# A change to a kernel

A Trainium2 kernel in Tile. Each change is traced through the code before it is run; then its result is given, and at the end why.

## The inputs

From the reference program:

~~~python
D_MODEL = 1024
BATCH = 1
SEQ = 4096
DEPTH = 2
DEC_BATCH = 8
DEC_SEQ = 16
PAST_LEN = 2048
CHUNK = 64
N_A_LAYERS = DEPTH // 2
N_B_LAYERS = DEPTH - N_A_LAYERS
D_RNN = D_MODEL
N_RG_BLOCKS = 4
RG_BLOCK = D_RNN // N_RG_BLOCKS
CONV_WIDTH = 4
RG_C = 8.0
N_HEADS = 16
HEAD_DIM = 64
N_KV_HEADS = 2
GROUP = N_HEADS // N_KV_HEADS
WINDOW = 128
WIN_CHUNKS = WINDOW // CHUNK
EPS = 1e-6
kernel_name = "yoco_rglru_swa_sink_stream_step"
_drawn_inputs = setup_inputs
def setup_inputs(seed: int = 0) -> dict:
    key = jax.random.key(seed)
    ks = iter(jax.random.split(key, 32))
    nrm = lambda shape, scale: jax.random.normal(next(ks), shape, jnp.float32) * scale
    f32 = jnp.float32
    kv_len = min(WINDOW, PAST_LEN)
    u = jax.random.uniform(next(ks), (N_A_LAYERS, D_RNN), f32, 0.9, 0.999)
    a_base = u ** (1.0 / RG_C)
    a_lambda = jnp.log(a_base) - jnp.log1p(-a_base)
    return {
        "x_prompt": nrm((BATCH, SEQ, D_MODEL), 1.0),
        "x_sample": nrm((DEC_BATCH, DEC_SEQ, D_MODEL), 1.0),
        "cache_k": nrm((DEC_BATCH, kv_len, N_KV_HEADS, HEAD_DIM), 1.0),
        "cache_v": nrm((DEC_BATCH, kv_len, N_KV_HEADS, HEAD_DIM), 1.0),
        "state_conv": nrm((N_A_LAYERS, DEC_BATCH, CONV_WIDTH - 1, D_RNN), 1.0),
        "state_rglru": nrm((N_A_LAYERS, DEC_BATCH, D_RNN), 0.5),
        "a_norm": 1.0 + nrm((N_A_LAYERS, D_MODEL), 0.02),
        "a_w_in": nrm((N_A_LAYERS, D_MODEL, 2 * D_RNN), D_MODEL ** -0.5),
        "a_conv_w": nrm((N_A_LAYERS, CONV_WIDTH, D_RNN), CONV_WIDTH ** -0.5),
        "a_conv_b": nrm((N_A_LAYERS, D_RNN), 0.02),
        "a_gate_a_w": nrm((N_A_LAYERS, N_RG_BLOCKS, RG_BLOCK, RG_BLOCK), RG_BLOCK ** -0.5),
        "a_gate_a_b": nrm((N_A_LAYERS, D_RNN), 0.02),
        "a_gate_x_w": nrm((N_A_LAYERS, N_RG_BLOCKS, RG_BLOCK, RG_BLOCK), RG_BLOCK ** -0.5),
        "a_gate_x_b": nrm((N_A_LAYERS, D_RNN), 0.02),
        "a_lambda": a_lambda,
        "a_w_out": nrm((N_A_LAYERS, D_RNN, D_MODEL), D_RNN ** -0.5),
        "kv_norm": 1.0 + nrm((D_MODEL,), 0.02),
        "w_kv": nrm((D_MODEL, 2 * N_KV_HEADS * HEAD_DIM), D_MODEL ** -0.5),
        "k_norm": 1.0 + nrm((HEAD_DIM,), 0.02),
        "b_norm": 1.0 + nrm((N_B_LAYERS, D_MODEL), 0.02),
        "b_w_in": nrm((N_B_LAYERS, D_MODEL, 2 * N_HEADS * HEAD_DIM), D_MODEL ** -0.5),
        "q_norm": 1.0 + nrm((N_B_LAYERS, HEAD_DIM), 0.02),
        "sinks": nrm((N_B_LAYERS, N_HEADS), 0.5),
        "b_w_out": nrm((N_B_LAYERS, N_HEADS * HEAD_DIM, D_MODEL), (N_HEADS * HEAD_DIM) ** -0.5),
    }
def setup_inputs(seed=0):
    import zlib
    import numpy as np
    out = dict(_drawn_inputs(seed))
    spreads = {}
    factors = {'a_norm': 2.806,
     'a_gate_a_b': 8.0,
     'a_gate_x_b': 7.769,
     'kv_norm': 2.813,
     'k_norm': 2.894,
     'b_norm': 8.0,
     'q_norm': 8.0,
     'sinks': 34.256}
    for name, (base, spread) in spreads.items():
        noise = np.random.default_rng([zlib.crc32(name.encode()), seed]).standard_normal(out[name].shape)
        drawn = base * np.exp(spread * noise) if base else spread * noise
        out[name] = __import__('jax').numpy.asarray(drawn.astype(out[name].dtype))
    for name, factor in factors.items():
        out[name] = (out[name] * factor).astype(out[name].dtype)
    return out
~~~

## The kernel

This version passes the check below. Parts that the changes do not touch are left out, as marked.

~~~python
from contextlib import ExitStack
import concourse.bass as bass
import concourse.tile as tile
from concourse import mybir
from concourse.masks import make_identity
from concourse._compat import with_exitstack
F16 = mybir.dt.float16
BF16 = mybir.dt.bfloat16
F32 = mybir.dt.float32
U32 = mybir.dt.uint32
I32 = mybir.dt.int32
AF = mybir.ActivationFunctionType
OP = mybir.AluOpType
AX = mybir.AxisListType.X
PSUM = bass.MemoryType.PSUM
DRAM = bass.MemoryType.DRAM
P = 128
KT = 8
NB = 256
NS = 128
EPS = 1e-6
XS = 64.0
V_AN, V_CW, V_CB, V_BA, V_BX, V_LAM, V_KN, V_BN, V_QN = 0, 1, 5, 6, 7, 8, 9, 10, 11
OGS = 2.0 ** -39 * (1 - 2.0 ** -9)
PASSES = ((0, 0), (0, 1), (1, 0))
class Env:
    def col(self):
        self.ncol = getattr(self, "ncol", 0) + 1
        return self.cols[:, self.ncol - 1:self.ncol]
def after(e, i):
    return e.tc.issue_after(getattr(i, "ins", i))
def bc(ap, n):
    return ap.unsqueeze(2).to_broadcast([ap.shape[0], ap.shape[1], n])
def pow2_floor(e, m, div, lo, tag):
    nc = e.nc
    p = e.sm.tile(list(m.shape), F32, name="p2" + tag)
    nc.vector.tensor_scalar(p, m, 1.0 / div, lo, op0=OP.mult, op1=OP.max)
    nc.vector.tensor_scalar(p.bitcast(U32), p.bitcast(U32), 0x7F800000, None, op0=OP.bitwise_and)
    return p
def rsqrt(e, v, scale, eps, tag):
    nc = e.nc
    w = list(v.shape)
    x = e.sm.tile(w, F32, name="rx" + tag)
    y = e.sm.tile(w, F32, name="ry" + tag)
    t = e.sm.tile(w, F32, name="rt" + tag)
    if isinstance(eps, float):
        nc.vector.tensor_scalar(x, v, scale, eps, op0=OP.mult, op1=OP.add)
    else:
        nc.vector.scalar_tensor_tensor(x, v, scale, eps, op0=OP.mult, op1=OP.add)
    nc.vector.tensor_scalar(t.bitcast(U32), x.bitcast(U32), 1, None, op0=OP.logical_shift_right)
    nc.vector.tensor_scalar(y.bitcast(I32), t.bitcast(I32), -1.0, float(0x5F3759DF), op0=OP.mult, op1=OP.add)
    nc.vector.tensor_scalar(x, x, -0.5, None, op0=OP.mult)
    for _ in range(3):
# ... lines 54 to 57 left out
def absmax_rows(e, mx, fac, tag):
    m1 = e.sm.tile([P, 1], F32, name="m1" + tag)
    e.nc.vector.tensor_tensor_reduce(mx, mx, fac, scale=1.0, scalar=2.0 ** -100, op0=OP.mult, op1=OP.max, accum_out=m1)
# ... lines 61 to 63 left out
    ps = e.ps_s.tile([P, 512], F32, name=e.t_pss)[:, :P]
    nc.tensor.matmul(ps, m1.to_broadcast([P, P]), e.ident, start=True, stop=True)
    m2 = e.sm.tile([P, 1], F32, name="m2" + tag)
    nc.vector.tensor_reduce(m2, ps, axis=AX, op=OP.max)
# ... lines 68 to 75 left out
class Prep:
# ... lines 77 to 91 left out
    def largest(self, pieces):
        e = self.e
        for i, (k, c0, c1) in enumerate(self.ranges):
# ... lines 95 to 100 left out
    def rest(self, ends):
        if isinstance(ends, list):
            for k, t in enumerate(ends):
# ... lines 104 to 115 left out
    def finish(self):
# ... lines 117 to 125 left out
        for i, (k, c0, c1) in enumerate(self.ranges[self.pool:], self.pool):
            r = self.raw[k][:, c0:c1]
            nc.gpsimd.tensor_tensor(r, r, gs[:, i:i + 1].to_broadcast([P, c1 - c0]), op=OP.mult)
        for i, (k, c0, c1) in enumerate(self.ranges):
            f, r = w[:, k].bitcast(F16), self.raw[k][:, c0:c1]
            hi, lo = f[:, c0:c1], f[:, wid + c0:wid + c1]
            if i < self.pool:
                nc.scalar.activation(hi, r, AF.Copy, scale=gs[:, i:i + 1])
                self.ready = nc.vector.scalar_tensor_tensor(lo, r, gs[:, i:i + 1], hi, op0=OP.mult, op1=OP.subtract)
            else:
                nc.scalar.activation(hi, r, AF.Copy)
                nc.gpsimd.tensor_tensor(lo, r, hi, op=OP.subtract)
        return s_, si
def part(w, k, a, c0, c1):
    n = w.shape[-1]
    return w[:, k].bitcast(F16)[:, a * n + c0:a * n + c1]
def prep_slot(e, slot, src, fac, facabs, ends, wid=512, pool=6, act=()):
    w = e.wp.tile([P, KT, wid], F32, name=f"w{slot}")
    p = Prep(e, w, src, [(k, 0, wid) for k in range(KT)], ends, pool, act)
    return p.factors(fac, facabs) if ends is not None else p
def rstd_of(e, a, b, out):
    nc = e.nc
    w = list(out.shape)
    x, y, t = (e.sm.tile(w, F32, name=f"r{c}n{w[1]}", bufs=2 if w[1] < 4 else 1) for c in "xyt")
    if b is None:
        nc.vector.tensor_scalar(x, a, 1024 * EPS, None, op0=OP.add)
    else:
        nc.vector.scalar_tensor_tensor(x, a, 1024 * EPS, b, op0=OP.add, op1=OP.add)
    nc.vector.tensor_scalar(t.bitcast(U32), x.bitcast(U32), 1, None, op0=OP.logical_shift_right)
    nc.vector.tensor_scalar(y.bitcast(I32), t.bitcast(I32), -1.0, float(0x5F3759DF + (11 << 23)), op0=OP.mult, op1=OP.add)
    nc.vector.tensor_scalar(x, x, -0.5 * 2.0 ** -22, None, op0=OP.mult)
    for i in range(3):
        nc.vector.tensor_tensor(t, y, y, op=OP.mult)
        nc.vector.tensor_tensor(t, t, x, op=OP.mult)
        last = nc.vector.scalar_tensor_tensor(out if i == 2 else y, t, 1.5, y, op0=OP.add, op1=OP.mult)
    return last
def pair_rows(e, x, r, hi, lo):
    e.nc.scalar.activation(hi, x, AF.Copy, scale=r)
    e.nc.vector.scalar_tensor_tensor(lo, x, r, hi, op0=OP.mult, op1=OP.subtract)
def squares(e, x, out):
    junk = e.tmp.tile([P, 512], BF16, name="junk", bufs=1)
    e.nc.scalar.activation(junk, x, AF.Square, accum_out=out)
def mm3(e, ps, w, x, ks, every=None):
    nc = e.nc
    for i, k in enumerate(ks):
        for j, (a, b) in enumerate(PASSES):
            nc.tensor.matmul(ps, w(k, a), x(k, b), start=(i == 0 and j == 0), stop=(i == len(ks) - 1 and j == 2))
        if (i + 1) % (every or (2 if ps.shape[-1] > NB else 4)) == 0:
            yield
# ... lines 175 to 180 stand in the diff
        f()
    for g in gens:
        for _ in g:
            i += 1
            for f in sides.get(i, ()):
                f()
    return i
def dyn_scale(e, mx, tag):
    nc = e.nc
    with e.tc.high_priority():
        s, p = inv_scale(e, absmax_rows(e, mx, e.one8[:, 0:mx.shape[1]], tag), 13, tag)
    si = e.sm.tile([P, 1], F32, name="di" + tag)
    nc.vector.tensor_scalar(si, p, 2.0 ** -13 / XS, None, op0=OP.mult)
    return s, si
def a_weights_head(e):
    nc = e.nc
    v = e.vec
    work = e.tmp.tile([P, 2, NB], F32, name="tr", bufs=1).rearrange("p a b -> p (a b)")
    t, z, z2, acc = (work[:, KT * i:KT * i + KT] for i in range(4))
    lam = v[:, V_LAM]
    nc.scalar.activation(t, lam, AF.Abs)
    nc.scalar.activation(t, t, AF.Exp, scale=-1.0)
    nc.vector.tensor_scalar(z, t, 2.0, None, op0=OP.add)
    nc.vector.reciprocal(z, z)
    nc.vector.tensor_tensor(z, z, t, op=OP.mult)
    nc.vector.tensor_tensor(z2, z, z, op=OP.mult)
    nc.vector.tensor_scalar(acc, z2, 1.0 / 21, 1.0 / 19, op0=OP.mult, op1=OP.add)
    for d in (17, 15, 13, 11, 9, 7, 5, 3, 1):
        nc.vector.tensor_tensor(acc, acc, z2, op=OP.mult)
        nc.vector.tensor_scalar(acc, acc, 1.0 / d, None, op0=OP.add)
    nc.vector.tensor_tensor(acc, acc, z, op=OP.mult)
    nc.vector.tensor_scalar(t, lam, 0.0, None, op0=OP.min)
    nc.vector.scalar_tensor_tensor(t, acc, -2.0, t, op0=OP.mult, op1=OP.add)
    e.clh = e.keep.tile([P, KT], F32, name="clh")
    e.nclh = e.keep.tile([P, KT], F32, name="nclh")
    nc.vector.tensor_scalar(e.clh, t, 4.0, None, op0=OP.mult)
    nc.vector.tensor_scalar(e.nclh, t, -4.0, None, op0=OP.mult)
    e.hb = e.keep.tile([P, 2, KT], F32, name="hb")
    nc.vector.tensor_scalar(e.hb, v[:, V_BA:V_BX + 1], 0.5, None, op0=OP.mult)
    e.acw = e.keep.tile([P, KT], F32, name="acw")
    nc.vector.tensor_tensor(e.acw, e.vabs[:, V_CW], e.vabs[:, V_CW + 1], op=OP.add)
    for k in (2, 3):
        nc.vector.tensor_tensor(e.acw, e.acw, e.vabs[:, V_CW + k], op=OP.add)
    e.sstate = e.keep.tile([P, NB], F32, name="sstate")
    sc = e.sstate[:, 0:192].rearrange("p (j b t) -> p j b t", j=KT, b=8)
    nc.sync.dma_start(sc, e.ins["state_conv"])
    e.sconv = sc
# ... lines 228 to 287 left out
def a_pair_gates(e, p):
    nc = e.nc
    _, gi = e.prep[p][1].finish()
# ... lines 291 to 299 left out
class BlockA:
# ... lines 301 to 307 left out
    def load(self):
        e = self.e
        self.x = [e.tmp.tile([P, 1024], F32, name="xt", bufs=2) for _ in range(self.n // P)]
        for st, x in enumerate(self.x):
            e.load(x, self.src[st])
    def rstd(self):
# ... lines 314 to 317 left out
        for st, x in enumerate(self.x):
# ... lines 319 to 322 left out
    def norm(self):
        e, nc = self.e, self.e.nc
        self.xn = e.tmp.tile([P, 2, KT, NB], F16, name="xn", bufs=2)
        for st, x in enumerate(self.x):
            hi, lo = self.xp[st], e.tmp.tile([P, 1024], F16, name="xp", bufs=3)
            pair_rows(e, x, self.r[:, st:st + 1], hi, lo)
            for a, t in enumerate((hi, lo)):
                self.turned = nc.sync.dma_start_transpose(out=self.xn[:, a, :, st * P:(st + 1) * P], in_=t)
        self.mx = e.sm.tile([P, 4], F32, name="amax")
    def proj(self, p, half, mid=None):
        e, n = self.e, self.n
        W = e.wA[p]
        ps = e.ps_m.tile([P, 2, NB], F32, name="pm")[:, :, :n]
        for t in range(2):
# ... lines 337 to 339 left out
            run(mm3(e, ps[:, t], lambda k, a: part(W, k, a, c * P, c * P + P), lambda k, b: self.xn[:, b, k, :n],
                range(KT)))
        return ps
    def conv(self, p, mid=None):
        e, n, nc = self.e, self.n, self.e.nc
        if p == 0 and self.sample:
            hg = [e.tmp.tile([P, 512], F32, name="bw").rearrange("p (b c) -> p b c", b=4) for _ in range(2)]
# ... lines 347 to 380 left out
    def silu(self, p, mid=None):
# ... lines 382 to 384 left out
        act = nc.scalar.activation(v, pg, AF.Tanh, scale=e.sgate[p])
        e.anchor = nc.vector.scalar_tensor_tensor(v, v, 1.0, pg, op0=OP.add, op1=OP.mult), act
        self.st[p].append(v)
    def gates(self, p):
# ... lines 389 to 393 left out
        for w_, ps in enumerate((pr, pi)):
# ... lines 395 to 400 left out
        for t in range(2):
            j = 2 * p + t
            nc.scalar.activation(tr[:, t], pr[:, t], AF.Tanh, bias=e.hb[:, 0, j:j + 1], scale=e.sga[p])
            nc.scalar.activation(ti[:, t], pi[:, t], AF.Tanh, bias=e.hb[:, 1, j:j + 1], scale=e.sga[p])
            nc.scalar.activation(th[:, t], tr[:, t], AF.Tanh, bias=e.nclh[:, j:j + 1], scale=e.nclh[:, j:j + 1])
            nc.scalar.activation(a[:, t], tr[:, t], AF.Exp, bias=e.clh[:, j:j + 1], scale=e.clh[:, j:j + 1])
# ... lines 407 to 436 left out
    def split(self):
# ... lines 438 to 443 left out
        self.hl = h
        pair = lambda p, x: h[:, x, 2 * p:2 * p + 2, :n]
        for p in range(4):
            src = self.hg[p]
            hi, lo = (pair(p, x) for x in range(2))
            nc.scalar.activation(hi, src, AF.Copy, scale=s)
# ... lines 450 to 453 left out
    def out(self, u, each=False):
        e, nc, h = self.e, self.e.nc, self.hl
        st, o = divmod(u, 2)
        if st * P >= self.n:
            return
        ps = e.ps_m.tile([P, 512], F32, name="pm")
        W = e.wO[o]
        run(mm3(e, ps, lambda k, a: h[:, a, k, st * P:(st + 1) * P], lambda k, b: part(W, k, b, 0, 512), range(KT)))
        x = e.tmp.tile([P, 512], F32, name=e.t_res, bufs=e.b_res)
        with after(e, e.turned):
            e.load(x, self.src[st, :, 512 * o:512 * o + 512])
        dve = nc.vector.scalar_tensor_tensor(x, ps, self.inv[:, o:o + 1], x, op0=OP.mult, op1=OP.add)
        e.anchor = dve, e.anchor[1]
        e.store(e.x1[self.bi][st, :, 512 * o:512 * o + 512], x)
        if not u:
            self.ss1 = e.sm.tile([P, 2, 2], F32, name="ss1")
        squares(e, x, self.ss1[:, o, st:st + 1])
        self.xo.append((u, x))
        if u == 2 * self.n // P - 1 or (o and each):
            self.norm_out()
# ... lines 474 to 489 left out
def layer_a(e):
    bs = BlockA(e, -1)
    blocks = [BlockA(e, i) for i in range(e.nblk)]
    b0 = blocks[0]
    bs.load()
# ... lines 495 to 499 left out
    with e.tc.high_priority():
        bs.rstd()
        bs.norm()
    a_pair_load(e, 0)
    b0.load()
    a_weights_head(e)
    a_pair_in(e, 0)
    b0.rstd()
    b0.norm()
    with after(e, bs.turned):
        a_pair_gload(e, 0)
        a_pair_load(e, 1)
        a_pair_gload(e, 1)
    a_pair_gin(e, 0)
    for p in range(4):
        bs.conv(p)
        bs.silu(p)
        if p == 3:
            blocks[1].norm()
        if p:
            a_pair_gates(e, p)
        def mid():
            if p == 0:
                a_pair_gates(e, p)
            if p < 3:
                a_pair_in(e, p + 1)
        b0.conv(p, mid)
        if p < 3:
            with after(e, e.prep[p + 1][0].ready), after(e, b0.turned):
                if p < 2:
                    a_pair_load(e, p + 2)
                    a_pair_gload(e, p + 2)
                a_pair_gin(e, p + 1)
        if p:
            b0.gates(p - 1)
        b0.silu(p)
        if p == 0:
            blocks[1].load()
        elif p == 2:
            blocks[1].rstd()
        bs.gates(p)
    e.store(e.outs["s_conv"], e.sconv)
    e.store(e.outs["s_h"], e.sh0)
    e.turned = b0.turned
    with after(e, e.turned):
        a_out_load(e)
    prev = b0
    wb = b_weights(e)
    for i in range(1, e.nblk):
# ... lines 549 to 563 stand in the diff
            load_xn(e, -1, e.xs)
        b.conv(0, step)
        step()
        b.silu(0)
        if last:
            e.wQ.append(b_fetch(e, "q0", 0))
        step()
        prev.gates(3)
        if nxt:
            nxt.load()
            nxt.rstd()
        step()
# ... lines 576 to 588 stand in the diff
        step()
        if first:
            a_out_finish(e)
        if last:
            e.wG.append(b_fetch(e, "g0", 2))
        b.gates(1)
        step()
        if last:
            e.wKV = b_fetch(e, "kv", "4a")
        if first:
            bs.split()
            b.conv(3)
            b.silu(3)
            prev.split()
            for o in range(2):
                bs.out(o)
            for o in range(4):
                prev.out(o)
            b.gates(2)
            cache_load(e)
        else:
            b.conv(3, step)
            step()
# ... lines 612 to 617 stand in the diff
            step()
            if last:
                e.wG.append(b_fetch(e, "g1", 3))
                break
            b.gates(2)
            step()
            if i == 3:
                cache_max(e)
        prev = b
    b.gates(2)
    prev.out(1, True)
    b.gates(3)
    return prev, b
def cache_load(e):
    nc = e.nc
    mx = e.sm.tile([P, 3], F32, name="mxc", bufs=1)
    for i in range(3):
        t = e.tmp.tile([P, 1024], F32, name="xt", bufs=2)
        if i < 2:
            e.load(t.rearrange("p (b k) -> p b k", b=4), e.ins["cache_kT"][:, 4 * i:4 * i + 4])
        else:
            e.load(t.rearrange("p (b d) -> p b d", b=8), e.ins["cache_vT"])
        nc.vector.tensor_reduce(mx[:, i:i + 1], t, axis=AX, op=OP.max, apply_absolute_value=True)
    e.gqc, e.mk, e.mv = e.col(), e.col(), e.col()
    nc.vector.tensor_scalar(e.gqc, e.vec[:, V_QN, 0:1], 0.125, None, op0=OP.mult)
    gqa = e.sm.tile([P, 1], F32, name="gqa", bufs=1)
    nc.scalar.activation(gqa, e.gqc, AF.Abs)
    e.mc = [absmax_rows(e, mx[:, 0:2], gqa.to_broadcast([P, 2]), "c"), absmax_rows(e, mx[:, 2:3], e.one8[:, 0:1], "c")]
def cache_max(e):
    for c, m in zip((e.mk, e.mv), e.mc):
        e.nc.vector.tensor_scalar(c, absmax_all(e, m, "c"), 1.0 / XS, None, op0=OP.mult)
def b_eps(e, s, cols):
    nc = e.nc
    t = e.sm.tile([P, 1], F32, name="epst")
    nc.vector.tensor_scalar(t, s, XS, None, op0=OP.mult)
    nc.vector.tensor_tensor(t, t, t, op=OP.mult)
    nc.vector.tensor_scalar(t, t, EPS, None, op0=OP.mult)
    nc.vector.tensor_copy(cols, t.to_broadcast(list(cols.shape)))
def b_group(e, name, src, fac, facabs):
    nc = e.nc
    wid = src.shape[2]
    dst = e.dram.tile([P, KT, wid], F32, name=name)
    def piece(k):
        t = e.tmp.tile([P, 512], F32, name="bw")[:, :wid]
        e.load(t, src[:, k])
        return t
    mx = e.sm.tile([P, KT], F32, name="mx8", bufs=3)
    t = piece(0)
# ... lines 666 to 672 stand in the diff
    while not e.scale_ok:
        yield
    s, p = inv_scale(e, m1, 10, "w")
    gs = e.sm.tile([P, KT], F32, name="gs8")
    nc.vector.tensor_scalar(gs, fac, s, None, op0=OP.mult)
    s_, si = e.col(), e.col()
    nc.vector.tensor_copy(s_, s)
    nc.vector.tensor_scalar(si, p, 2.0 ** -10 / XS, None, op0=OP.mult)
    for k in range(KT):
        yield
        w = e.tmp.tile([P, 512], F32, name="bp", bufs=1)[:, :wid]
        hi, lo = (w.bitcast(F16)[:, a * wid:a * wid + wid] for a in range(2))
        nc.scalar.activation(hi, t, AF.Copy, scale=gs[:, k:k + 1])
        nc.vector.scalar_tensor_tensor(lo, t, gs[:, k:k + 1], hi, op0=OP.mult, op1=OP.subtract)
        yield
        e.store(dst[:, k], w)
        if k + 1 < KT:
            t = piece(k + 1)
    yield dst, s_, si
def b_quad(e, name, src, fac, facabs):
    nc = e.nc
    dst = e.dram.tile([8, P, 4, 512], F32, name=name)
    tile2 = lambda: e.tmp.tile([P, 512], F32, name="bw")
    def piece(i):
        t = tile2()
        e.load(t, src[i // KT][:, i % KT])
        return t
    mx = [e.sm.tile([P, KT], F32, name="mx8", bufs=3) for _ in range(2)]
    t = piece(0)
# ... lines 702 to 708 stand in the diff
    nc.vector.tensor_tensor(m1, m1, m2, op=OP.max)
    yield
    while not e.scale_ok:
        yield
    s, p = inv_scale(e, m1, 10, "w")
    gs = e.sm.tile([P, KT], F32, name="gs8")
    nc.vector.tensor_scalar(gs, fac, s, None, op0=OP.mult)
    s_, si = e.col(), e.col()
    nc.vector.tensor_copy(s_, s)
    nc.vector.tensor_scalar(si, p, 2.0 ** -10 / XS, None, op0=OP.mult)
    add = nc.gpsimd.tensor_tensor
    def pair(t, k, c, blocks):
        w = e.tmp.tile([P, 512], F32, name="bp", bufs=1).bitcast(F16).rearrange("p (a n) -> p a n", a=2)
        nc.scalar.activation(w[:, 0], t, AF.Copy)
        nc.vector.tensor_tensor(w[:, 1], t, w[:, 0], op=OP.subtract)
        for h, i in enumerate(blocks):
            d = dst[i].bitcast(F16)[:, k].rearrange("p (a n) -> p a n", a=2)
            e.store(d[:, :, 256 * c:256 * c + 256], w[:, :, 256 * h:256 * h + 256])
    for k in range(4):
        for c in range(2):
            xy = []
            for r in range(2):
                t = tile2()
                for o in range(2):
                    e.load(t[:, 256 * o:256 * o + 256], src[o][:, k + 4 * r, 256 * c:256 * c + 256])
                xy.append(t)
            yield
            for r, t in enumerate(xy):
                g = gs[:, k + 4 * r:k + 4 * r + 1].to_broadcast([P, 512])
                nc.gpsimd.tensor_tensor(t, t, g, op=OP.mult)
            x, y = xy
            pair(x, k, c, (0, 7))
            yield
            pair(y, k, c, (1, 6))
            yield
            (b11, b12), (b21, b22) = ((t[:, 0:256], t[:, 256:512]) for t in xy)
            add(b11, b12, b11, op=OP.subtract)
            add(b12, b22, b12, op=OP.subtract)
            add(b22, b22, b11, op=OP.subtract)
            add(b21, b21, b22, op=OP.subtract)
            pair(x, k, c, (4, 3))
            yield
            pair(y, k, c, (5, 2))
            yield
    yield dst, s_, si
class Ring:
    def __init__(self, e, slots, blocks, total):
        self.e, self.blocks, self.total, self.n = e, blocks, total, 0
        self.places = [w[:, 4 * h:4 * h + 4] for w in slots for h in range(2)]
        for i in (2, 3):
            self.load(i)
    def load(self, i):
        if i < self.total:
            self.e.load(self.places[i % 4], self.blocks[i % 7])
    def block(self):
        return self.places[self.n % 4]
    def next(self):
        self.n += 1
        self.load(self.n + 3)
PRODUCTS = ("xA11", "wA12", "xS2", "zS3", "xS1", "zA22", "xS4")
def strassen(e, A, x, inv, done):
    nc = e.nc
    mac = lambda t, ps: nc.vector.scalar_tensor_tensor(t, ps, inv, t, op0=OP.mult, op1=OP.add)
    banks = {}
    for i, (b, name) in enumerate((p[0], p[1:]) for p in PRODUCTS):
# ... lines 774 to 780 stand in the diff
                                 stop=k == 3 and j == 2,
                                 skip_group_check=True)
            if k == 1:
                yield
        e.ring.next()
        if i == 0:
            mac(x[0][0], ps)
        elif i == 1:
            mac(x[0][0], ps)
            done(0, 0)
        elif i == 2:
            u = e.big.tile([P, 1024], F32, name="xs")[:, 0:512]
            nc.scalar.activation(u, ps, AF.Copy, scale=inv)
            nc.gpsimd.tensor_tensor(x[1][0], x[1][0], u, op=OP.add)
        elif i == 3:
            mac(x[1][1], ps)
        elif i == 4:
            mac(x[1][1], ps)
            done(1, 1)
        elif i == 5:
            mac(x[1][0], ps)
            done(1, 0)
        else:
            mac(x[0][1], ps)
            done(0, 1)
        yield
def b_weights(e):
    nc = e.nc
    e.wb = {}
    e.eps = e.keep.tile([P, 18], F32, name="epsqk")
    e.rf = e.keep.tile([P, KT], F32, name="rfo")
    e.bsg, e.sob = [], []
    e.ukv = e.col()
    def group(name, *a):
        for r in b_group(e, name, *a):
            if r is None:
                yield
        e.wb[name] = r[0]
        return r[1:]
    kn, bn = ((e.vec[:, v], e.vabs[:, v]) for v in (V_KN, V_BN))
    s, si = yield from group("kv", e.ins["w_kv"], *kn)
    nc.vector.tensor_scalar(e.ukv, si, 1.0 / XS, None, op0=OP.mult)
    b_eps(e, s, e.eps[:, 16:18])
    for g in range(2):
        s, si = yield from group(f"q{g}", e.ins["b_q"][g], *bn)
        b_eps(e, s, e.eps[:, 8 * g:8 * g + 8])
    for g in range(2):
        s, si = yield from group(f"g{g}", e.ins["b_gate"][g], *bn)
        t = e.col()
        nc.vector.tensor_scalar(t, si, 0.5 / XS, None, op0=OP.mult)
        e.bsg.append(t)
        nc.vector.tensor_scalar(e.rf[:, 4 * g:4 * g + 4], e.one8[:, 0:4], t, None, op0=OP.mult)
    for r in b_quad(e, "o", e.ins["b_w_out"], e.rf, e.rf):
        if r is None:
            yield
    e.wb["o"] = r[0]
    e.sob = [r[2], r[2]]
def b_fetch(e, name, slot):
    src = e.wb[name]
    w = e.wp.tile(list(src.shape), F32, name=f"w{slot}")
    for k in range(0, KT, 4):
        e.load(w[:, k:k + 4], src[:, k:k + 4])
    return w
def b_fetch_quad(e, name, o, slot):
    w = e.wp.tile([P, KT, 512], F32, name=f"w{slot}")
    for h, i in enumerate(((0, 1), (7, 6))[o]):
        e.load(w[:, 4 * h:4 * h + 4], e.wb[name][i])
    return w
def b_consts(e):
    nc = e.nc
    store = e.cst
    used = [0]
    def k(shape):
        n, a = 1, used[0]
        for d in shape[1:]:
            n *= d
# ... lines 857 to 914 left out
class BlockB:
    def __init__(self, e, bi, before=None):
# ... lines 917 to 919 left out
        self.V, self.Q, self.PT, self.hl, self.hs = {}, {}, {}, None, None
        self.kT = e.tmp.tile([P, 4, 384], F16, name="kT")
        self.ss, self.kf, self.qf = {}, {}, []
        self.before, self.after = before, None
# ... lines 924 to 939 left out
    def kv(self, st):
        e, nc = self.e, self.e.nc
        ps = e.ps_m.tile([P, 512], F32, name="pm")[:, :256]
        x = self.lhs(st)
        yield from mm3(e, ps, lambda k, b: x(k, b), lambda k, a: part(e.wKV, k, a, 0, 256), range(KT))
# ... lines 945 to 948 left out
        nc.scalar.activation(vt[:, 0], ps[:, 128:256], AF.Copy, scale=sc)
        nc.vector.scalar_tensor_tensor(vt[:, 1], ps[:, 128:256], sc, vt[:, 0], op0=OP.mult, op1=OP.subtract)
        if self.sample or self.last(st):
# ... lines 952 to 967 left out
    def last(self, st):
        return not self.sample and self.bi == self.e.nblk - 1 and st == 1
    def q(self, st, g):
        e, nc = self.e, self.e.nc
        ps = e.ps_m.tile([P, 512], F32, name="pm")
        x = self.lhs(st)
        yield from mm3(e, ps, lambda k, b: x(k, b), lambda k, a: part(e.wQ[g], k, a, 0, 512), range(KT))
# ... lines 975 to 982 left out
    def qk_norm(self, st):
# ... lines 984 to 988 left out
        if self.sample or self.last(st):
# ... lines 990 to 1024 left out
    def gate(self, p):
        e, n, nc = self.e, self.n, self.e.nc
        if p == 0:
            self.sg = e.big.tile([P, KT, NB], F32, name="hg")
        W = e.wG[p // 2]
        ps = e.ps_m.tile([P, 2, NB], F32, name="pm")[:, :, :n]
        for t in range(2):
            c = (p % 2) * 2 + t
            yield from mm3(e, ps[:, t], lambda k, a: part(W, k, a, c * P, c * P + P), lambda k, b: self.xn[:, k // 4, b, k % 4, :n],
                range(KT))
        sg = self.sg[:, 2 * p:2 * p + 2, :n]
        nc.scalar.activation(sg, ps, AF.Tanh, scale=e.bsg[p // 2])
        nc.vector.scalar_tensor_tensor(sg, sg, 1.0, ps, op0=OP.add, op1=OP.mult)
    def scores(self, st, c):
# ... lines 1039 to 1045 left out
        for g in range(2):
# ... lines 1047 to 1050 left out
            for j2 in (0, 2):
# ... lines 1052 to 1057 left out
                for y in range(2):
                    j = j2 + y
                    h = 4 * g + j
                    nc.vector.tensor_tensor_reduce(s_[:, y, lo:192], ps[:, y, lo:192], e.bias[:, lo:],
                                                   scale=e.nsf[:, h:h + 1], scalar=e.nsink[:, h:h + 1], op0=OP.add,
                                                   op1=OP.min, accum_out=negm[:, j:j + 1])
                    nc.scalar.activation(s_[:, y, lo:192], s_[:, y, lo:192], AF.Exp, bias=negm[:, j:j + 1], scale=-1.0,
                                         accum_out=den[:, j:j + 1])
                    ss.append(s_[:, y])
                if j2 == 0:
                    yield
# ... lines 1069 to 1072 left out
            for j in range(4):
                hi = ph[:, j, hi0:hi0 + 192]
                nc.scalar.activation(hi[:, lo:], ss[j][:, lo:192], AF.Copy, scale=ri[:, j:j + 1])
# ... lines 1076 to 1083 left out
            yield
    def values(self, st, c):
# ... lines 1086 to 1096 left out
        for i, (b, V) in enumerate(prods):
# ... lines 1098 to 1102 left out
    def split(self, q0, q1):
        e, nc = self.e, self.e.nc
        if self.hl is None:
            self.hl = e.big.tile([P, 4, 2, 4, P], F16, name="hghl")
        st, q = divmod(q0, P)
        q = slice(q, q + q1 - q0)
        def pair(hl, src):
            nc.scalar.activation(hl[:, :, 0, :, q], src, AF.Copy)
            for i in range(src.shape[1]):
                nc.gpsimd.tensor_tensor(hl[:, i, 1, :, q], src[:, i], hl[:, i, 0, :, q], op=OP.subtract)
        sg = self.sg.rearrange("p (h k) t -> p h k t", h=2)
        if st == 0:
            pair(self.hl[:, 0:2], sg[:, :, :, q])
            return
        if self.hs is None:
            self.hs = e.tmp.tile([P, 3, 2, 4, P], F16, name="hs", bufs=1)
# ... lines 1119 to 1125 left out
        pair(self.hl[:, 2:3], sg[:, 1:2, :, q0:q1])
        pair(self.hs, S[:, 1:4])
        pair(self.hl[:, 3:4], S[:, 0:1])
    def sample_scores(self, j):
# ... lines 1130 to 1136 left out
        for src, x0, x1, f in ((raw, 0, 256, e.fcs), (rv, 256, 384, e.vs)):
            nc.scalar.activation(c_[:, :, 0, x0:x1], src, AF.Copy, scale=f)
# ... lines 1139 to 1141 left out
        yield
        for x in range(2):
# ... lines 1144 to 1154 left out
            for g in range(2):
                nc.vector.tensor_tensor_reduce(s2[:, g], ps[:, g, 0:144], e.bias_s[:, g], scale=e.nsfs[:, g:g + 1],
                                               scalar=e.nsink_s[:, g:g + 1], op0=OP.add, op1=OP.min,
                                               accum_out=negm[:, g:g + 1])
                nc.scalar.activation(s2[:, g], s2[:, g], AF.Exp, bias=negm[:, g:g + 1], scale=-1.0, accum_out=den[:, g:g + 1])
            ri = softmax_inv(e, negm, e.nsink_s, den)
            for g in range(2):
                for x0, x1, h0, l0 in ((0, 128, 0, 128), (128, 144, 256 + 16 * (b % 4), 320 + 16 * (b % 4))):
                    w = x1 - x0
                    nc.scalar.activation(ph[:, 2 * x + g, h0:h0 + w], s2[:, g, x0:x1], AF.Copy, scale=ri[:, g:g + 1])
                    nc.vector.scalar_tensor_tensor(ph[:, 2 * x + g, l0:l0 + w], s2[:, g, x0:x1], ri[:, g:g + 1],
                                                   ph[:, 2 * x + g, h0:h0 + w], op0=OP.mult, op1=OP.subtract)
            yield
        pT = e.tmp.tile([P, 4, 3, P], F16, name="pT")
        nc.sync.dma_start_transpose(out=pT.rearrange("p a b c -> p (a b) c"), in_=ph.rearrange("p a b -> p (a b)"))
        self.PT[j] = pT, c_
        yield
    def sample_values(self, j):
        e, nc = self.e, self.e.nc
        vx = self.V[0][1]
        pT, c_ = self.PT.pop(j)
        if j % 2 == 0:
            self.po = e.ps_v.tile([P, 4, 128], F32, name="po")
        po = self.po
        for x in range(2):
            vc = lambda h, g: c_[:, x, h, 256 + 64 * g:320 + 64 * g]
            vn = lambda h, g: vx[:, (2 * j + x) // 4, h, 64 * g:64 * g + 64]
            prods = [(0, vc, 0), (0, vc, 1), (1, vc, 0), (2, vn, 0), (2, vn, 1)]
            for i, (blk, V, h) in enumerate(prods):
                for g in range(2):
                    nc.tensor.matmul(po[64 * g:64 * g + 64, 2 * (j % 2) + x], V(h, g), pT[:, 2 * x + g, blk], start=i == 0,
                                     stop=i == 4)
        if j % 2 == 0:
            return
        pv = po.rearrange("p b (i t) -> p b i t", t=16)
        for i in range(KT):
            og = self.sg[:, i, 32 * (j - 1):32 * (j + 1)].rearrange("p (b t) -> p b t", t=16)
            nc.vector.scalar_tensor_tensor(og, pv[:, :, i], OGS, og, op0=OP.mult, op1=OP.mult)
    def out(self, o):
        e, nc, hl = self.e, self.e.nc, self.hl
        ps = e.ps_m.tile([P, 512], F32, name="pm")
        W = e.wOb[o]
        yield from mm3(e, ps, lambda k, a: hl[:, k // 4, a, k % 4], lambda k, b: part(W, k, b, 0, 512), range(KT), 1)
        x = self.load_x(0, o)
        nc.vector.scalar_tensor_tensor(x, ps, e.oi[o][1], x, op0=OP.mult, op1=OP.add)
        e.store(e.outs["ys"][0, :, 512 * o:512 * o + 512], x)
    def out_all(self):
# ... lines 1202 to 1208 stand in the diff
    nc = e.nc
    w = list(den.shape)
    d = e.sm.tile(w, F32, name=f"d{w[1]}")
    r = e.sm.tile(w, F32, name=f"ri{w[1]}")
    nc.vector.tensor_tensor(d, negm, nsink, op=OP.subtract)
    nc.scalar.activation(d, d, AF.Exp)
    nc.vector.tensor_tensor(d, d, den, op=OP.add)
    nc.vector.tensor_scalar(d, d, 2.0 ** -10, None, op0=OP.mult)
    nc.vector.reciprocal(r, d)
    return r
def layer_b(e, prev, tail):
    with after(e, e.turned):
        e.store(e.outs["s_old"], e.ins["cache_tail"])
    e.cc0 = e.tmp.tile([P, 2, 2, 384], F16, name="cc0", bufs=1)
    bs = BlockB(e, -1)
    bs.xn = e.xs
    b0 = BlockB(e, 0)
    prev.out(2, True)
    prev.out(3, True)
    run(bs.q(0, 0))
    e.store(e.outs["p_h"], e.carry)
    run(bs.kv(0))
    tail.split()
    run(bs.q(0, 1))
    bs.qk_norm(0)
    e.wOb = []
    sc = [bs.sample_scores(j) for j in range(4)]
    step = lambda j, n=1: [next(sc[j]) for _ in range(n)]
    step(0)
    tail.out(0)
    run(bs.gate(0))
    b0.load_xn()
    tail.out(1)
    run(bs.gate(1))
    tail.out(2)
    e.wOb.append(b_fetch_quad(e, "o", 0, 5))
    step(0)
    step(1)
    run(bs.gate(2))
    step(0, 2)
    tail.out(3)
    e.wOb.append(b_fetch_quad(e, "o", 1, 6))
    step(1)
    run(bs.gate(3))
    step(1, 2)
    bs.sample_values(0)
    step(2)
    units = [(0, 0), (0, 1), (1, 0), (1, 1)]
    last, nxt = None, b0
    for i in range(e.nblk + 1):
        b = nxt
        nxt = BlockB(e, i + 1, b) if i + 1 < e.nblk else None
        sides = {}
        at = lambda i, f: sides.setdefault(i, []).append(f)
        def score_at(gen, first, step, n=4):
            for j in range(n):
                at(int(first + step * j), lambda: next(gen, None))
        def value_at(blk, u, pos):
            at(pos, lambda: blk.values(*u))
            at(pos, lambda: blk.split(P * u[0] + 64 * u[1], P * u[0] + 64 * u[1] + 64))
        if b is None:
            value_at(last, (1, 0), 0)
            value_at(last, (1, 1), 2)
            weave([last.out_all()], sides)
# ... lines 1273 to 1280 stand in the diff
            at(6, lambda: step(3))
            at(7, lambda: step(2, 2))
            at(10, lambda: step(3))
            at(12, lambda: step(3, 2))
            at(14, lambda: bs.sample_values(2))
# ... lines 1286 to 1305 stand in the diff
        last = b
@with_exitstack
def tile_kernel(ctx, tc, ins, outs):
    nc = tc.nc
    e = Env()
    e.nc, e.tc, e.ins, e.outs = nc, tc, ins, outs
    e.nblk = ins["xp"].shape[0]
    pool = lambda name, bufs, **k: ctx.enter_context(tc.tile_pool(name=name, bufs=bufs, **k))
    e.keep = pool("keep", 1)
    e.sm = pool("sm", 2)
    e.wp = pool("wp", 1)
    e.big = pool("big", 1)
    e.dram = pool("dram", 1, space=DRAM)
    e.load = lambda o, i: nc.sync.dma_start(o, i)
    e.store = lambda o, i: nc.sync.dma_start(o, i)
    e.cols = e.keep.tile([P, 96], F32, name="cols")
    e.one8 = e.keep.tile([P, KT], F32, name="one8")
    nc.vector.memset(e.one8, 1.0)
    e.ident = e.keep.tile([P, P], F32, name="ident")
    make_identity(nc, e.ident)
    nc.vector.tensor_scalar(e.ident, e.ident, XS, None, op0=OP.mult)
    e.vec = e.keep.tile([P, 12, KT], F32, name="vec")
    nc.sync.dma_start(e.vec, ins["vecs"])
    e.cst = e.keep.tile([P, 1184], F32, name="cst")
    e.x1 = {b: e.dram.tile([2 if b >= 0 else 1, P, 1024], F32, name=f"x1_{b}") for b in range(-1, e.nblk)}
    e.xq = {b: e.dram.tile([2 if b >= 0 else 1, 2, P, 2, 512], F16, name=f"xq_{b}") for b in range(-1, e.nblk)}
    ctx.enter_context(tc.manual_schedule(engines={mybir.EngineType.PE}))
    with ExitStack() as a:
        e.t_res, e.b_res, e.t_pair, e.b_pair = "xr", 4, "xp", 3
        e.t_pss = "pss"
        e.tmp = a.enter_context(tc.tile_pool(name="tmpa", bufs=2))
        psum = lambda name, bufs: a.enter_context(tc.tile_pool(name=name, bufs=bufs, space=PSUM))
        e.ps_m, e.ps_g, e.ps_s = psum("psm", 5), psum("psg", 2), psum("pss", 1)
        prev, tail = layer_a(e)
    with ExitStack() as b:
        e.t_res, e.b_res, e.t_pair, e.b_pair = "xt", 4, "qh", 2
        e.t_pss = "po"
        e.tmp = b.enter_context(tc.tile_pool(name="tmpb", bufs=2, reuse_waits="tile"))
        psum = lambda name, bufs: b.enter_context(tc.tile_pool(name=name, bufs=bufs, space=PSUM, reuse_waits="tile"))
        e.ps_m, e.ps_a, e.ps_v = psum("psm", 4), psum("psa", 2), psum("psv", 2)
        e.ps_s = e.ps_v
        layer_b(e, prev, tail)
def pack(inputs):
    import numpy as np
    g = {k: np.asarray(v) for k, v in inputs.items()}
    c = np.ascontiguousarray
    r = {}
    xp = g["x_prompt"][0]
# ... lines 1354 to 1380 left out
    ps = f(16) * f(2) ** (np.arange(1, 17) // 2).astype(f)
# ... lines 1382 to 1397 left out
def unpack(o):
    import numpy as np
# ... lines 1400 to 1410 left out
def kernel(**inputs):
    import concourse.bacc as _bacc
    from concourse.bass_utils import run_bass_kernel_spmd as _run
# ... lines 1414 to 1423 left out
~~~

## The check

Each version is built for the chip and then run in the instruction-level simulator with its race detector on. The run must end, and the outputs must be finite and agree with the reference within bounds. A version can fail by a data race, a semaphore race, a deadlock, NaN or inf, wrong values, a read of memory that it has not written, or a refusal by the build. The simulator fills memory that was never written with NaN and refuses most reads of bytes that still belong to an earlier tile. Tile gives a tile its slot at its first write; tiles of one tag take their slots in the order in which the code first writes them, while other ready work may be reordered; a deadlock over slots is found when the kernel is built. The race detector takes semaphore waits and drains, with what follows from them, as order. Queue order serves between TensorE's matmuls and transposes, except in the row-tile case below; on another engine it does not order a compute instruction's write after an earlier compute instruction's read, whatever the distance. It also counts as data races, when nothing orders them, two engines on one PSUM bank and 32-partition quadrant, reads included; two matmuls from different row tiles of one tiling mode into one bank and quadrant; and two Pool instructions in which different Q7 cores both read or both write the same 16 partitions, the cores being counted from each operand's start partition. A wait on an engine's compute instruction covers its earlier compute instructions. Most reads of SBUF or PSUM bytes last written under another tensor's name are refused, padding included.

## Change 1, to the kernel above

~~~diff
--- before.py
+++ after.py
@@ -175,6 +175,10 @@
 def run(gen):
     for _ in gen:
         pass
+def take(gen, n):
+    for _ in range(n):
+        next(gen)
+        yield
 def weave(gens, sides):
     i = 0
     for f in sides.get(0, ()):
@@ -549,15 +553,15 @@
         b = blocks[i]
         nxt = blocks[i + 1] if i + 1 < e.nblk else None
         first, last = i == 1, nxt is None
-        def step(scale=False):
-            e.scale_ok = scale
+        e.scale_ok = True
+        def step():
             if i > 1:
                 with after(e, e.anchor[0]), after(e, e.anchor[1]):
                     next(wb, None)
         if last:
             e.scale_ok = True
             left = sum(1 for _ in wb)
-            print("LEFT", left)
+            assert not left, left
             e.wQ, e.wG = [], []
             b_consts(e)
             e.xs = e.big.tile([P, 1024], F32, name="xs").bitcast(F16).rearrange("p (o a k t) -> p o a k t", o=2, a=2, k=4)
@@ -576,13 +580,14 @@
         b.conv(1, step)
         step()
         b.silu(1)
-        step(True)
+        step()
         if last:
             e.wQ.append(b_fetch(e, "q1", 1))
         b.gates(0)
         if nxt:
             nxt.norm()
         step()
+        e.scale_ok = False
         b.conv(2, step)
         step()
         b.silu(2, None if first else prev.split)
@@ -612,6 +617,7 @@
             for o in range(1 if last else 4):
                 prev.out(o, last)
                 step()
+            e.scale_ok = True
             if last:
                 e.store(e.outs["p_conv"], e.hist)
             b.silu(3)
@@ -666,7 +672,6 @@
     for k in range(KT):
         yield
         nc.vector.tensor_reduce(mx[:, k:k + 1], t, axis=AX, op=OP.max, apply_absolute_value=True)
-        yield
         t = piece((k + 1) % KT)
     m1 = absmax_rows(e, mx, facabs, "w")
     yield
@@ -702,7 +707,6 @@
     for i in range(2 * KT):
         yield
         nc.vector.tensor_reduce(mx[i // KT][:, i % KT:i % KT + 1], t, axis=AX, op=OP.max, apply_absolute_value=True)
-        yield
         if i + 1 < 2 * KT:
             t = piece(i + 1)
     m1, m2 = (absmax_rows(e, m, facabs, "w") for m in mx)
@@ -774,7 +778,7 @@
         first = b not in banks
         if first:
             banks[b] = e.ps_m.tile([P, 512], F32, name="pm")
-        ps, W, a_ = banks[b], e.ring.block(), A[name]
+        ps, W, a_ = banks[b], e.ring.block(), A(name)
         for k in range(4):
             for j, (a, c) in enumerate(PASSES):
                 nc.tensor.matmul(ps, a_[:, a, k], part(W, k, c, 0, 512), start=first and k == 0 and j == 0,
@@ -1202,7 +1206,9 @@
         e = self.e
         x = [[self.load_x(st, o) for o in range(2)] for st in range(2)]
         names = ("A11", "A12", "A22", "S1", "S2", "S3", "S4")
-        A = {m: self.hl[:, i] if i < 4 else self.hs[:, i - 4] for i, m in enumerate(names)}
+        def A(name):
+            i = names.index(name)
+            return self.hl[:, i] if i < 4 else self.hs[:, i - 4]
         done = lambda st, o: e.store(e.outs["yp"][self.bi][st, :, 512 * o:512 * o + 512], x[st][o])
         yield from strassen(e, A, x, e.oi[0][0], done)
 def softmax_inv(e, negm, nsink, den):
@@ -1273,8 +1279,8 @@
             break
         if last is not None:
             score_at(last.scores(1, 1), 0, 3)
-            value_at(last, (1, 0), 8)
-            value_at(last, (1, 1), 20)
+            value_at(last, (1, 0), 11)
+            value_at(last, (1, 1), 24)
         else:
             at(5, lambda: step(2))
             at(6, lambda: bs.sample_values(1))
@@ -1286,20 +1292,25 @@
             at(19, lambda: bs.sample_values(3))
         if nxt:
             for j, u in enumerate(units[:3]):
-                score_at(b.scores(*u), 22 + (10 if last else 8) * j, 2.5 if last else 2)
-            value_at(b, (0, 0), 40)
+                score_at(b.scores(*u), (26 if last else 22) + 8 * j, 2)
+            value_at(b, (0, 0), 41)
             value_at(b, (0, 1), 50)
         else:
             for j, u in enumerate(units):
-                score_at(b.scores(*u), 20 + 8 * j, 2)
-            value_at(b, (0, 0), 38)
-            value_at(b, (0, 1), 45)
+                score_at(b.scores(*u), 26 + 6 * j, 1.75)
+            value_at(b, (0, 0), 41)
+            value_at(b, (0, 1), 48)
         if nxt:
             at(2, nxt.load_xn)
         dense = [b.kv(0), b.kv(1)] + [b.q(st, g) for st in range(2) for g in range(2)]
         if last is None:
             at(19, lambda: bs.split(0, NS))
-        out = [last.out_all()] if last else [bs.out(o) for o in range(2)]
+        if last:
+            out = [last.out_all()]
+            dense[3:3] = [take(out[0], 2)]
+            dense[2:2] = [take(out[0], 2)]
+        else:
+            out = [bs.out(o) for o in range(2)]
         weave(dense + [b.gate(p) for p in range(4)] + out, sides)
         if last is None:
             e.ring = Ring(e, e.wOb, e.wb["o"], 7 * e.nblk)
~~~

### Trace

1. Hunks in diff order.
 - `take(gen, n)` is new: n `next` calls, each followed by a yield.
 - `layer_a`: `step` loses its argument. `e.scale_ok` is now True from the block start, False before `b.conv(2, step)`, and True again after the out loop. `print("LEFT", left)` becomes `assert not left`.
 - `b_group` and `b_quad`: one yield per piece leaves the max loops (tags `bw`, `mx8`).
 - `strassen` and `out_all`: the dict `A` becomes a function that indexes `hl` or `hs` when called.
 - `layer_b`: positions of values and scores move. Two `take(out[0], 2)` enter `dense`, so two products run early (PSUM tag `pm`, 4 slots; `xt`, 4 slots; ring).

2. The assert. Here nblk = 4096/256 = 16, so `step` acts for i = 2..14, which is 13 blocks. Steps per block:
 - positions 1-8: conv(0) mid, step, after silu(0), after gates(3), conv(1) mid, step, after silu(1), after gates(0);
 - positions 9-14: conv(2) mid, step, after silu(2), after gates(1), conv(3) mid, step;
 - positions 15-20: four in the out loop, then two.
 The mid call counts once per conv, since in the first loop the same parameter runs `a_pair_in(e, p + 1)`. In total 13 × 20 = 260.

3. Yields needed. Each `b_group` has 8 + 1 + 16 = 25, and five of them make 125. `b_quad` has 16 + 1 + 8 × 5 = 57. The sum is 182 before scale waits. `scale_ok` is False at positions 9-18, so one wait costs at most 10 yields, and six cost at most 60. 182 + 60 = 242 is below 260, so `left` is 0 and the assert holds.

4. Can the scale now run at a harmful place? `inv_scale` leads to a matmul into tag `pss` and a VectorE reduce of it, now possibly inside a conv's mid. The bank is not the one of `pm`, so its `start=True` clears no foreign bits: the Trainium skill's PSUM page limits that clear to the bank and quadrants written. `pss` has one slot, but writer and reader stand together in the code, so its release depends on nothing later. `prev.split`, which has its own `dyn_scale`, runs between positions 10 and 11, where the scale is barred. The edges of `after` lead only from earlier anchors. No cycle follows.

5. The removed yields. `tensor_reduce` on `t` is followed by `piece(k + 1)` into the other `bw` slot. The pair stands in the same order as before, only without a step between, and the tile's own dependencies carry the order. The weights finish before i = 15, where `sum` exhausts the generator, so `e.wb["q0"]` exists at `b_fetch`.

6. Weave indices with `last`. `mm3` yields 2 for a 256-wide kv, 4 for q, 4 for gate. Inserting at 3 and then at 2 gives kv0, kv1, take, q00, take, q01, q10, q11:
 - kv 1-4, take 5-6, q00 7-10, take 11-12, q01 13-16, q10 17-20, q11 21-24;
 - gates 25-40, the remainder of `out_all` 41-50.
 `out_all` has 7 × 2 = 14 yields; four are taken and ten remain, so no `next` meets an exhausted generator. The latest side is 50 and does run.

7. Do the early products read written data? Products 0 and 1 use A11 and A12, that is `hl[:, 0]` and `hl[:, 1]`. These are written by the `split` calls for st = 0, at 41 and 50 of the previous trip (41 and 48 in the trip without `nxt`). Product 2 uses S2 from `hs`, first at 41. `split` for st = 1 runs at 11 and 24, so all 128 columns are written by then. The function form matters, because at 5 `self.hs` is still None. In the closing trip the splits are at 0 and 2, and product 2 begins after 4.

8. Is `values(0, 0)` at 41 late enough for the gate? gate3 yields last at 40; its Tanh and multiply run on resumption, before side 41. `sg` has one slot under `hg`: the old block's last reader is the split at 24, and gate0's first write comes after 28. In trip 0 there are no takes, gates end at 36 and the total is 52, so 41 and 50 both run.

9. Scores. With `last` and `nxt`: 26-32, 34-40, 42-48, after q11 is through. Without: 26, 27, 29, 31; 32, 33, 35, 37; 38, 39, 41, 43; 44, 45, 47, 49. Could a third live `pT` block? In the last form unit (0, 1) has transposes at 33 and 37 and unit (1, 0) one at 39, all before (0, 0) is read at 41. Only the g = 1 first-half matmuls stand between on TensorE; their `psa` slot is freed by the reduces into `s_`, which do not need that transpose. The values matmul at 41 therefore issues and frees the slot. At 45 against 48 the same chain holds. The allocation line of `pT` in `scores` is left out.

10. The `x` bank of `strassen` now lives from 5 to 50, across four q and four gate tiles of `pm`. Slots come from a free pool, so the others share three. Product 2 adds with `start=False`, and its bits survive because no other tile shares that bank. The read by `mac` is ordered with later TensorE writes by the tile's dependencies. Peak if q tiles are held until `qk_norm`: q00, x, w, q01, which is four. Whether q or kv keeps its bank longer stands in lines left out; the printed V evacuation in `kv` follows its matmuls directly.

11. The four `xt` tiles load at 5 instead of 37. Their previous holders' stores stand in the trip before or, for trip 1, partly ahead of the loop. `hghl` has one slot: `b.hl` first written at 41 waits for the reads of the old `hl` up to product 5, and those do not depend on it. Only non-TensorE work is held back.

12. The ring exists before trip 1. `block` and `next` keep product order 0..6, so each place is reloaded only after its product.

13. Forecast: the riskiest new access is the long-held `x` bank in a four-slot tag, closed by three free slots and prompt evacuations. The remaining doubt is a slot deadlock through unseen lines. A pass is expected.

Verdict before the run: it passes the check (chance of passing: 80 in 100).

### Result

The version passed the check. It also gave the right result on a Trainium2 chip.

## Why change 1 passed

A near version read memory that it had not written, or went out of bounds:

~~~text
RuntimeError: Attempt to read data for sbuf tensor hg_18585 (id: 1759) accessed memory that's potentially conflicting with
  - hg_17623 (line 1035, id: 1650)
~~~

From that version to this one (the hunks that bear on the fault; 10 others are left out):

~~~diff
--- before.py
+++ after.py
@@ -803,13 +809,4 @@
             done(0, 1)
         yield
-def in_turn(a, b):
-    gens = [a, b]
-    while gens:
-        for g in list(gens):
-            for _ in range(2):
-                if next(g, 0) == 0:
-                    gens.remove(g)
-                    break
-                yield
 def b_weights(e):
     nc = e.nc
@@ -1294,12 +1293,12 @@
         if nxt:
             for j, u in enumerate(units[:3]):
-                score_at(b.scores(*u), *((24 + 9 * j, 2.25) if last else (22 + 8 * j, 2)))
-            value_at(b, (0, 0), 40)
+                score_at(b.scores(*u), (26 if last else 22) + 8 * j, 2)
+            value_at(b, (0, 0), 41)
             value_at(b, (0, 1), 50)
         else:
             for j, u in enumerate(units):
-                score_at(b.scores(*u), 20 + 8 * j, 2)
-            value_at(b, (0, 0), 38)
-            value_at(b, (0, 1), 45)
+                score_at(b.scores(*u), 26 + 6 * j, 1.75)
+            value_at(b, (0, 0), 41)
+            value_at(b, (0, 1), 48)
         if nxt:
             at(2, nxt.load_xn)
@@ -1307,9 +1306,11 @@
         if last is None:
             at(19, lambda: bs.split(0, NS))
-        gates = chain(*[b.gate(p) for p in range(4)])
         if last:
-            weave(dense + [in_turn(gates, last.out_all())], sides)
+            out = [last.out_all()]
+            dense[3:3] = [take(out[0], 2)]
+            dense[2:2] = [take(out[0], 2)]
         else:
-            weave(dense + [gates, bs.out(0), bs.out(1)], sides)
+            out = [bs.out(o) for o in range(2)]
+        weave(dense + [b.gate(p) for p in range(4)] + out, sides)
         if last is None:
             e.ring = Ring(e, e.wOb, e.wb["o"], 7 * e.nblk)
~~~

The tightest place is the gate tile `self.sg`. It is tag `hg` in pool `big`, one slot, and each `gate(p)` fills only a quarter of it. `split` for st 0 reads all eight columns through `sg[:, :, :, q]`. The check's rule decides: most reads of bytes last written under another tensor's name are refused.

Here the gates yield at 25 to 40. The Tanh and multiply of gate 3 run only when the generator resumes after 40, on the way to yield 41. `value_at(b, (0, 0), 41)` is thus the first position at which all four quarters are written; 40 would come one resumption early.

The near version interleaved gates and products through `in_turn`, two yields each. Its dense part ended at 20, so gates yielded at 21, 22, 25, 26 and so on to 49, 50. Its values stood at 40 (38 without `nxt`), when only gates 0 and 1 had been evacuated. The other half of the slot still held the previous block's gates, which fits `hg_18585` against `hg_17623`. The reader is likely the `values`, just before the `split`; the message does not name it.

The trace in hindsight. The forecast was right. Step 8 decided it: it places gate 3's evacuation on the resumption after 40 and before side 41, and the recount with `mm3`'s yields (2, 4 and 4) agrees. One detail is false: step 9 says that only the g = 1 first-half matmuls stand between 39 and 41 on TensorE, but by step 6's own count gate 3's last matmuls (to yield 40) and product 2's first (to yield 41) stand there too. In the printed code neither of them reads the transpose, so step 9's conclusion stands. Step 13 ranks the long-held `x` bank as the riskiest access, while the near run broke at the gate tile of step 8. Steps 2 and 3 rest on `conv` calling `mid` once, step 9 on the unseen allocation of `pT` in `scores`, and step 10 on unseen evacuations in `q` and `kv`. The pass settles those doubts for this build: the assert held and no slot deadlock arose. The chip run also gave the right result.

To carry over. When generators are re-interleaved and side calls sit at fixed yield counts, recount where each producer's code after its last yield runs, and check that every side reading its whole one-slot tile comes after that resumption.
